# A change to a kernel

A Trainium2 kernel in raw Bass. Each change is traced through the code before it is run; then its result is given, and at the end why.

## The inputs

From the reference program:

~~~python
D_MODEL = 1024
BATCH = 1
SEQ = 512
DEPTH = 1
CHUNK = 64
Q_BLOCK = 128
MIX_WIDTH = D_MODEL
CONV_CH = MIX_WIDTH // 2
CONV_K = 31
N_HEADS = 8
V_HEAD_DIM = (MIX_WIDTH - CONV_CH) // N_HEADS
QK_NOPE_DIM = 64
QK_ROPE_DIM = 32
QK_HEAD_DIM = QK_NOPE_DIM + QK_ROPE_DIM
Q_LORA_RANK = D_MODEL // 4
KV_LORA_RANK = D_MODEL // 8
ROPE_THETA = 10000.0
IN_WIDTH = 2 * CONV_CH + Q_LORA_RANK + KV_LORA_RANK + QK_ROPE_DIM
N_GROUPS = 4
EXPERTS_PER_GROUP = 8
N_EXPERTS = N_GROUPS * EXPERTS_PER_GROUP
TOP_K = 2
D_EXPERT = D_MODEL // 4
EPS = 1e-6
DEPTH_2 = 2
HEAD_DIM = 64
SWA_Q_HEADS = 8
SWA_KV_HEADS = 2
SWA_G = SWA_Q_HEADS // SWA_KV_HEADS
DSA_Q_HEADS = 8
DSA_KV_HEADS = 1
DSA_G = DSA_Q_HEADS // DSA_KV_HEADS
IDX_HEADS = 8
IDX_DIM = 32
TOPK_MAX = 256
WINDOW = 128
BLOCK = 128
PLE_DIM = 256
MIX_WIDTH_2 = (SWA_Q_HEADS + DSA_Q_HEADS) * HEAD_DIM
D_FF = -(-(8 * D_MODEL) // (3 * 256)) * 256
DN_ALPHA = (2 * DEPTH_2) ** 0.25
DN_BETA = (8 * DEPTH_2) ** -0.25
NEG = -1e30
def setup_inputs(seed=0):
    out = dict(first_inputs(seed))
    for name, value in second_inputs(seed + 1).items():
        if name != "x":
            out[name + "_2"] = value
    return out
def setup_inputs(seed=0):
    import zlib
    import numpy as np
    out = dict(_drawn_inputs(seed))
    spreads = {}
    factors = {'b_ada': 4.89,
     'norm_mix': 8.0,
     'conv_b': 8.0,
     'conv_ln_g': 8.0,
     'conv_ln_b': 8.0,
     'q_a_norm': 8.0,
     'kv_a_norm': 8.0,
     'q_norm': 8.0,
     'k_norm': 8.0,
     'norm_ffn': 7.461,
     'b_group': 64.0,
     'b_expert': 8.0,
     'attn_sinks_2': 8.0,
     'idx_k_g_2': 64.0,
     'idx_k_b_2': 64.0}
    for name, (base, spread) in spreads.items():
        noise = np.random.default_rng([zlib.crc32(name.encode()), seed]).standard_normal(out[name].shape)
        drawn = base * np.exp(spread * noise) if base else spread * noise
        out[name] = __import__('jax').numpy.asarray(drawn.astype(out[name].dtype))
    for name, factor in factors.items():
        out[name] = (out[name] * factor).astype(out[name].dtype)
    return out
~~~

## The kernel

This version passes the check below. Parts that the changes do not touch are left out, as marked.

~~~python
from contextlib import ExitStack
import numpy as np
# ... lines 3 to 9 stand in the diff
S, D = 512, 1024
T, C8 = S // P, D // P
CONV, TAPS = 512, 31
# ... lines 13 to 16 left out
QR, KR = D // 4, D // 8
# ... lines 18 to 22 left out
FE = D // 4
# ... lines 24 to 26 left out
FF = 2816
FC = FF // P
PLE = 256
# ... lines 30 to 34 left out
SLOT = C8 * 2 * FE + 2 * D
XCOLS = 2 * S + P
ROUNDS = S // P
ARENA = 53200
# ... lines 39 to 44 stand in the diff
TURNED = [("qi", 0), ("qi", 1), ("ki", 0), ("ka", 0), ("ka", 1), ("qa", 0), ("qa", 1), ("qa", 2), ("qa", 3),
          ("kb", 0), ("qb", 0), ("qb", 1), ("qb", 2), ("qb", 3)]
UNITS = [(kind, t, h) for kind in "ab" for t in range(T) for h in range(8)]
TAKEN = -3e38
PICKS = KTOP // 8
class Banks:
    def __init__(self, before=None):
        self.before = before or [0] * 8
# ... lines 53 to 55 left out
    def take(self, key, bank=None, among=8):
        if bank is None:
            bank = self.next % among
            self.next = bank + 1
        self.where[key] = (bank, self.uses[bank])
        self.uses[bank] += 1
class Chain:
    def __init__(self, eng, sem):
        self.eng, self.sem, self.n = eng, sem, 0
# ... lines 65 to 67 left out
    def settle(self):
        self.eng.wait_ge(self.sem, self.n)
# ... lines 70 to 72 left out
    def restart(self):
        self.eng.sem_clear(self.sem)
# ... lines 75 to 91 left out
        for half in range(2):
# ... lines 93 to 112 left out
        for half in range(2):
# ... lines 114 to 124 left out
def plan_layer(before):
    b = Banks(before)
    for t in range(T):
        for half in range(2):
# ... lines 129 to 151 left out
    for t in range(T):
        for half in range(2):
            b.take(("mix", t, half))
        if t:
            for half in range(2):
                b.take(("x1T", t - 1, half))
# ... lines 158 to 160 left out
        for half in range(2):
            b.take(("pp", t, half))
    for half in range(2):
        b.take(("x1T", T - 1, half))
    for t in range(T):
        for half in range(2):
            b.take(("pg", t, half))
    for t in range(T):
# ... lines 169 to 178 stand in the diff
            if dt == BF16:
                ap = arena[:, off:off + n // 2].bitcast(BF16)
            elif dt == I32:
                ap = ap.bitcast(I32)
            if len(shape) == 2:
                return ap.rearrange("p (a b) -> p a b", a=shape[0])
            if len(shape) == 3:
                return ap.rearrange("p (a b c) -> p a b c", a=shape[0], b=shape[1])
            if len(shape) == 4:
                return ap.rearrange("p (a b c d) -> p a b c d", a=shape[0], b=shape[1], c=shape[2])
            return ap
        cursor = [0]
        def new(*shape, dt=F32):
            o = cursor[0]
            n = int(np.prod(shape))
            cursor[0] += (n + 1) // 2 if dt == BF16 else n
            cursor[0] += cursor[0] % 2
            return at(o, *shape, dt=dt)
        def sem(name):
            return ctx.enter_context(nc.semaphore(name))
        bank = [ctx.enter_context(nc.psum_tensor(f"bank{n}", [P, 512], F32)) for n in range(8)]
# ... lines 200 to 241 left out
        end_small, cursor[0] = cursor[0], first_small
# ... lines 243 to 255 left out
        lrs = new(T)
        assert cursor[0] <= end_small
# ... lines 258 to 263 stand in the diff
        base = cursor[0]
        rt0 = base
        ada_w = [at(base, C8, 512), at(base + 4096, C8, 512)]
        w_out = at(base, C8, D)
        off = base + 8192
# ... lines 269 to 303 left out
        H0 = cursor[0] - C8 * S - T * D
# ... lines 305 to 312 left out
        off = base + 4 * SLOT
# ... lines 314 to 351 left out
        dest = route(2, T, 2, dt=I32)
        slots_f = route(P)
        slots_i = route(P, dt=I32)
        idx_now = route(4, dt=I32)
        offB = base
        rest = IN2 - (IN2 - QI)
        w_in2 = [at(offB + C8 * rest, C8, IN2 - QI)]
        o = offB
# ... lines 360 to 362 left out
        assert FC * S <= C8 * rest
        o = offB
        turned = {}
        for key in TURNED[3:]:
            turned[key] = at(o, S)
            o += S
# ... lines 369 to 389 stand in the diff
            o += S
        IX = at(o, 3, S)
# ... lines 392 to 394 left out
        O2 = at(H0, 2, T, 512)
# ... lines 396 to 402 left out
        class Use:
# ... lines 404 to 412 left out
            def read(self, eng, key, i=0):
                n, u = self.b.where[key]
                eng.wait_ge(bank_full[n], self.b.before[n] + u + 1 + i * self.b.uses[n])
                return bank[n]
            def free(self, ins, key):
                ins.then_inc(bank_free[self.b.where[key][0]], 1)
            def evacuated(self, eng, key, i=0):
                n, u = self.b.where[key]
                eng.wait_ge(bank_free[n], self.b.before[n] + u + 1 + i * self.b.uses[n])
# ... lines 422 to 426 left out
        u2 = Use(b2)
        class Sig:
            def __init__(self, name, per):
                self.sem, self.per, self.n = sem(name), per, 0
            def inc(self, ins):
                ins.then_inc(self.sem, 1)
                self.n += 1
            def wait(self, eng, layer, k):
                eng.wait_ge(self.sem, layer * self.per + k)
# ... lines 436 to 443 left out
        s_apart = sem("apart")
# ... lines 445 to 508 left out
        d_pg = sem("w_pg_loaded")
        d_sm = sem("layer_small_loaded")
        d_ln1 = sem("ln1_loaded")
# ... lines 512 to 518 stand in the diff
        s_w1 = sem("second_rows_weighted")
        y_ix = Sig("index_scores_added", 3 * IXH)
        y_sel = Sig("selected", 3)
        y_neg = Sig("negated_max2", 64)
        y_pv = Sig("values_weighted2", 56)
        y_sinkd = Sig("sink_differences", T)
        y_sinke = Sig("sink_exponentials", T)
        y_mst = Sig("ln1_stats", T)
        y_mrs = Sig("ln1_rstd", T)
        y_x1 = Sig("ln1_done", T)
        y_ple = Sig("ple_done", 2 * T)
# ... lines 530 to 535 stand in the diff
        s_cmb = sem("combine_own")
        s_out = sem("out_stored")
        link_pe, link_dve, link_act, link_pool = sem("pe_own"), sem("dve_own"), sem("act_own"), sem("pool_own")
        slot_table = nc.dram_tensor("slot_table", (NE * S, 1), F32, kind="Internal").ap()
        sorted_rows = nc.dram_tensor("sorted_rows", (2 * S, D), F32, kind="Internal").ap()
        expert_rows = nc.dram_tensor("expert_rows", (2 * S, D), F32, kind="Internal").ap()
        block = ctx.enter_context(nc.Block())
        SMALL = 0
        def apart(eng):
            eng.sem_inc(s_apart, 1)
# ... lines 546 to 548 left out
        def weighted2(eng, n, l):
            kind, t, h = UNITS[n]
            if h == 7:
# ... lines 552 to 557 stand in the diff
            def load_ada(j):
                if j >= 2:
                    u1.evacuated(sp, ("ada", j - 2))
# ... lines 561 to 578 left out
            def load_expert(n, s, pre_use):
                sp.wait_ge(m_y, pre_use)
                for k, w in enumerate(("w_gate_e", "w_up_e")):
                    sp.dma_start(ring[s][:, :, k], i[w][0][bass.ds(n, 1)].rearrange("a (p c) n -> (a p) c n", c=C8)).then_inc(s_w[s], 16)
                sp.dma_start(ring_d[s], i["w_down_e"][0][bass.ds(n, 1)].rearrange("a (p c) n -> (a p) c n", c=2)).then_inc(s_w[s], 16)
# ... lines 584 to 610 left out
            with sp.Fori(0, LAYERS) as l:
                def of(name):
                    return i[name][bass.ds(l, 1)]
                def load_in(j):
                    a, b = IN_CUTS[j]
                    sp.dma_start(w_in2[j], of("w_in_2").rearrange("a (p c) n -> (a p) c n", c=C8)[:, :, a:b]).then_inc(d_in2[j], 16)
# ... lines 617 to 619 left out
                sp.dma_start(sinks, of("attn_sinks_2").rearrange("a n -> (a n)").partition_broadcast(P)).then_inc(d_sm, 16)
                sp.dma_start(ix_g, of("idx_k_g_2").rearrange("a n -> (a n)").partition_broadcast(P)).then_inc(d_sm, 16)
                sp.dma_start(ix_b, of("idx_k_b_2").rearrange("a n -> (a n)").partition_broadcast(P)).then_inc(d_sm, 16)
                sp.wait_ge(a_free, l + 1)
                apart(sp)
# ... lines 625 to 627 left out
                apart(sp)
                sp.dma_start(w_o2, of("w_o_2").rearrange("a (m p) n -> (a p) m n", p=P)).then_inc(d_o2, 16)
                u2.read(sp, ("s",) + UNITS[0], l)
                apart(sp)
                sp.dma_start(lnG, of("ln1_g_2").rearrange("a n -> (a n)").partition_broadcast(P)).then_inc(d_ln1, 16)
                sp.dma_start(lnB, of("ln1_b_2").rearrange("a n -> (a n)").partition_broadcast(P)).then_inc(d_ln1, 16)
                u2.read(sp, ("oT", 0), l)
                apart(sp)
                sp.dma_start(p_in, of("p_2").rearrange("l b (t p) n -> (l b p) t n", p=P)).then_inc(d_pp, 16)
                sp.dma_start(w_pp, of("w_pp_2").rearrange("a (c p) n -> (a p) c n", p=P)).then_inc(d_pp, 16)
                sp.dma_start(w_pg, of("w_pg_2").rearrange("a (p c) n -> (a p) c n", c=C8)).then_inc(d_pg, 16)
                u2.read(sp, ("mix", T - 1, 1), l)
# ... lines 640 to 646 stand in the diff
                y_x1.wait(sp, l, T)
                apart(sp)
                sp.dma_start(lnG, of("ln2_g_2").rearrange("a n -> (a n)").partition_broadcast(P)).then_inc(d_ln2, 16)
                sp.dma_start(lnB, of("ln2_b_2").rearrange("a n -> (a n)").partition_broadcast(P)).then_inc(d_ln2, 16)
# ... lines 651 to 659 stand in the diff
            sp.wait_ge(s_out, 16 * T)
        small = [
            (freqs, i["freqs"].partition_broadcast(P)),
# ... lines 663 to 676 left out
            (gate_a, i["b_ada"][0, 2 * D:3 * D].partition_broadcast(P)),
# ... lines 678 to 682 left out
        def _(pool):
            own = Chain(pool, link_pool)
            for k, (dst, src) in enumerate(small):
                pool.dma_start(dst, src, allow_slow_non_contiguous=True).then_inc(s_small, 16)
# ... lines 687 to 736 left out
            with pool.Fori(0, n_rounds) as r:
                with pool.Fori(0, NE // 4) as it:
                    own.restart()
                    for s in range(4):
                        n = r * NE + it * 4 + s
                        pool.wait_ge(m_st[s], SCATTERED + 16 * (r * (NE // 4) + it))
                        own.link(pool.tensor_copy(idx_now[:, s:s + 1], slots_i[:, bass.ds((it * 4 + s) * ROUNDS + r, 1)]))
                        pool.wait_ge(m_ya, n + 1 + CREDIT)
                        pool.wait_ge(m_yb, n + 1 + CREDIT)
# ... lines 746 to 756 left out
            with pool.Fori(0, LAYERS) as l:
                own.restart()
                y_kst.wait(pool, l, 1)
# ... lines 760 to 762 left out
                for t in range(T):
                    rstd_of(t, lambda: y_mst.wait(pool, l, t + 1), y_mrs.inc)
                for t in range(T):
                    rstd_of(t, lambda: y_est.wait(pool, l, t + 1), y_ers.inc)
        @block.scalar
        def _(act):
            own = Chain(act, link_act)
            act.wait_ge(s_c, 16)
            act.activation(c_silu, c_in, ACT.Silu).then_inc(s_silu, 1)
            act.wait_ge(s_x, 16 * T)
            for t in range(T):
                act.activation(HT[:, t * 2:t * 2 + 2], X[:, t], ACT.Square, accum_out=ss[:, t:t + 1]).then_inc(s_ss, 1)
# ... lines 775 to 840 left out
            for m in range(MC):
                act.wait_ge(s_cnorm, m + 1)
                act.activation(mixT[:, m], DW[:, m], ACT.Silu, bias=cln_b[:, m:m + 1], scale=cln_g[:, m:m + 1]).then_inc(s_yconv, 1)
# ... lines 844 to 859 left out
            act.sem_inc(m_silu, CREDIT)
            act.sem_inc(m_atc, CREDIT)
            act.sem_inc(m_yb, CREDIT)
            def silu(n, s):
                act.wait_ge(m_gu, n + 1 + CREDIT)
                act.wait_ge(m_a, n - 2 + 1 + CREDIT)
                act.activation(SG[:, s % 2], bank[s % 2][:, 0:FE], ACT.Silu).then_inc(m_silu, 1)
            def copy_at(n, s):
                act.wait_ge(m_at, n + 1 + CREDIT)
                act.wait_ge(m_y, n - 2 + 1 + CREDIT)
                act.copy(AT[:, s % 2], bank[2 + s % 2][:, 0:2 * P].rearrange("p (c m) -> p c m", c=2)).then_inc(m_atc, 1)
            def copy_y(n, it, s):
                act.wait_ge(m_y, n + 1 + CREDIT)
                act.wait_ge(m_st[s], SCATTERED + 16 * it)
                act.copy(Y[:, s, 512:], bank[5 + 2 * (s % 2)][:]).then_inc(m_yb, 1)
            act.wait_ge(s_rounds, 1)
            n_rounds = act.value_load(rounds[0:1, 0:1], min_val=1, max_val=ROUNDS)
            with act.Fori(0, n_rounds) as r:
                with act.Fori(0, NE // 4) as it:
                    n = r * NE + it * 4
                    for s in range(4):
                        silu(n + s, s)
                        if s:
                            copy_y(n + s - 1, r * (NE // 4) + it, s - 1)
                        copy_at(n + s, s)
                    copy_y(n + 3, r * (NE // 4) + it, 3)
            for t in range(T):
# ... lines 887 to 892 stand in the diff
                    a, b = IN_CUTS[j]
                    ps = u2.read(act, ("in", t, j), l)
                    u2.free(act.copy(PJ[:, t, a:b], ps[:, 0:b - a]), ("in", t, j))
                def take_turned(key, dst):
                    ps = u2.read(act, key, l)
                    u2.free(act.copy(dst, ps[:]), key)
                def take_tile(kind, t):
                    for half in range(2):
# ... lines 901 to 906 stand in the diff
                    take_in(t, 1)
                for key in TURNED[:3]:
                    take_turned(key, turned[key])
                n = 0
                for t in range(1, T):
                    for h in range(IXH):
                        if n >= 2:
                            y_ix.wait(act, l, n - 1)
# ... lines 915 to 922 left out
                def take_pt(n):
# ... lines 924 to 927 left out
                    ps = u2.read(act, ("pT", kind, t, h), l)
                    u2.free(act.copy(PT2[:, n % 3, 0:w], ps[:, 0:w]), ("pT", kind, t, h))
                for n, (kind, t, h) in enumerate(UNITS):
                    w = width(n)
                    kk = 0 if kind == "a" else 1
                    y_neg.wait(act, l, n + 1)
                    if n >= 3:
                        u2.evacuated(act, ("pT",) + UNITS[n - 3], l)
# ... lines 936 to 940 left out
                    if kind == "a" and h == 7:
                        y_sinkd.wait(act, l, t + 1)
                        y_sinke.inc(act.activation(es2[:, t], es2[:, t], ACT.Exp))
                for n in (len(UNITS) - 2, len(UNITS) - 1):
# ... lines 945 to 958 stand in the diff
                        if n >= 2:
                            y_ple.wait(act, l, n - 1)
                        ps = u2.read(act, ("pg", t, half), l)
                        u2.free(act.activation(SF[:, n % 2], ps[:], ACT.Sigmoid), ("pg", t, half))
# ... lines 963 to 974 stand in the diff
            dve.wait_ge(s_silu, 1)
            dve.tensor_copy(c_wide, c_silu.unsqueeze(2).broadcast_to([P, C8, P])).then_inc(s_cw, 1)
            dve.wait_ge(s_small, SMALL)
            own.link(dve.tensor_copy(pos, pos_i))
            def angles(cos, sin, blk, f0, n):
                for t in range(T):
                    own.mark(dve.tensor_scalar(sin[:, t], freqs[:, f0:f0 + n], pos[:, blk, t:t + 1], None, ALU.mult))
                own.settle()
                own.link(dve.tensor_scalar(cos, sin, 1 / (2 * np.pi), ROUND, ALU.mult, ALU.add))
                own.link(dve.tensor_scalar(cos, cos, -ROUND, None, ALU.add))
                for part in TWO_PI:
                    own.link(dve.scalar_tensor_tensor(sin, cos, -part, sin, ALU.mult, ALU.add))
# ... lines 987 to 989 left out
                own.mark(dve.tensor_scalar(cos, cos, float(np.pi / 2), None, ALU.add))
# ... lines 991 to 1081 left out
            def weighted(eng, n):
# ... lines 1083 to 1085 left out
                else:
                    eng.wait_ge(s_pv, t * (NH - 1) + h + 1)
# ... lines 1088 to 1097 left out
                u1.free(dve.tensor_copy(PT[:, n % 3, 0:(t + 1) * P], ps[:, 0:(t + 1) * P]), ("pT", t, h))
# ... lines 1099 to 1124 left out
            for t in range(T):
                if t:
                    dve.wait_ge(s_x1, t)
                for half in range(2):
                    cs = slice(512 * half, 512 * half + 512)
                    ps = u1.read(dve, ("mix", t, half))
                    u1.free(dve.tensor_tensor(xtmp[:, half], ps[:], gate_a[:, cs], ALU.mult), ("mix", t, half))
                for half in range(2):
                    cs = slice(512 * half, 512 * half + 512)
# ... lines 1134 to 1164 left out
            dve.tensor_tensor(gexp, GL, wide(ered[:, :, 0], NG), ALU.subtract).then_inc(s_gdiff, 1)
# ... lines 1166 to 1175 left out
            dve.tensor_tensor(ered[:, :, 4], ered[:, :, 2], ered[:, :, 1], ALU.subtract).then_inc(s_ediff, 1)
# ... lines 1177 to 1220 left out
            dve.sem_inc(m_a, CREDIT)
            dve.sem_inc(m_ya, CREDIT)
            dve.sem_inc(m_xw, CREDIT)
            u1.all_evacuated(dve, [("xsT", g, c) for g in range(2) for c in range(C8)])
            dve.wait_ge(s_pad, 1)
            def window(e, s):
                w0 = dve.value_load(win[0:1, bass.ds(e, 1)], min_val=0, max_val=2 * S)
                dve.tensor_copy(XW[s % 2], XsT[:, :, bass.ds(w0, P)]).then_inc(m_xw, 1)
            def product(n, s):
                dve.wait_ge(m_silu, n + 1 + CREDIT)
                dve.wait_ge(m_at, n - 2 + 1 + CREDIT)
                dve.tensor_tensor(A[:, s % 2], SG[:, s % 2], bank[s % 2][:, FE:], ALU.mult).then_inc(m_a, 1)
                window(n + 2, s)
            def copy_ya(n, it, s):
                dve.wait_ge(m_y, n + 1 + CREDIT)
                dve.wait_ge(m_st[s], SCATTERED + 16 * it)
                dve.tensor_copy(Y[:, s, 0:512], bank[4 + 2 * (s % 2)][:]).then_inc(m_ya, 1)
# ... lines 1238 to 1249 left out
            def stats(t):
                for half in range(2):
                    own.mark(dve.bn_stats(bst[:, t, half], X[:, t, 512 * half:512 * half + 512]))
                own.settle()
                return dve.bn_aggr(bag[:, t], bst[:, t])
            def normalise(t, gain, shift, rstd_ready):
                own.link(dve.scalar_tensor_tensor(X[:, t], X[:, t], bag[:, t, 0:1], gain, ALU.subtract, ALU.mult))
                rstd_ready()
                return dve.scalar_tensor_tensor(X[:, t], X[:, t], lrs[:, t:t + 1], shift, ALU.mult, ALU.add)
            for t in range(T):
# ... lines 1260 to 1264 left out
                stats(t).then_inc(s_mean, 1)
                dve.wait_ge(s_mean, t + 1)
# ... lines 1267 to 1272 stand in the diff
                dve.wait_ge(d_sm, 48 * (l + 1))
                own.mark(dve.tensor_scalar(nsinks, sinks, -1.0, None, ALU.mult))
                own.settle()
                def rotate(src, dst, cos, sin, heads, half, copies=1):
# ... lines 1277 to 1281 left out
                    own.settle()
                    for n in range(copies):
                        for k, op, lo in ((0, ALU.subtract, 0), (2, ALU.add, half)):
                            ins = dve.tensor_tensor(dst[n][:, :, :, lo:lo + half], r[k], r[k + 1], op)
                            if n < copies - 1 or lo == 0:
                                own.mark(ins)
                    y_rot.inc(ins)
                    own.settle()
# ... lines 1290 to 1303 left out
                y_kst.wait(dve, l, 1)
# ... lines 1305 to 1307 left out
                y_rot.wait(dve, l, 1)
                y_krs.wait(dve, l, 1)
# ... lines 1310 to 1316 left out
                for t in range(1, T):
                    w = (t + 1) * P
                    for h in range(IXH):
# ... lines 1320 to 1323 left out
                        else:
                            y_ix.wait(dve, l, n)
# ... lines 1326 to 1328 left out
                    y_ix.wait(dve, l, n)
# ... lines 1330 to 1342 left out
                y_rot.wait(dve, l, 2)
                rotate(heads_of(KA, 2, HD), [KD[:, :, :, n] for n in range(2)], c32, s32, 2, 32, copies=2)
                y_rot.wait(dve, l, 3)
# ... lines 1346 to 1350 left out
                y_rot.wait(dve, l, 4)
                rotate(heads_of(KB, 1, HD), [KBD[:, :, n:n + 1] for n in range(2)], c32, s32, 1, 32, copies=2)
                y_rot.wait(dve, l, 5)
                qb = heads_of(QB, 8, HD)
                rotate(qb, [qb], c32, s32, 8, 32)
                def row_max(n):
# ... lines 1357 to 1366 left out
                    if kind == "a" and h == 7:
                        y_neg.wait(dve, l, n + 1)
                        y_sinkd.inc(dve.tensor_tensor(es2[:, t], nmx2[:, 0, t], sinks, ALU.add))
                def take_o(kind, t):
                    kk = 0 if kind == "a" else 1
                    u2.evacuated(dve, ("s", kind, t, 7), l)
                    if kind == "a":
                        y_sinke.wait(dve, l, t + 1)
# ... lines 1375 to 1379 left out
                for n in range(len(UNITS) + 3):
                    if n < len(UNITS):
                        row_max(n)
                    if n < PICKS:
                        pick(2 * PICKS + n)
# ... lines 1385 to 1390 stand in the diff
                        cs = slice(512 * half, 512 * half + 512)
                        ps = u2.read(dve, ("mix", t, half), l)
                        u2.free(dve.scalar_tensor_tensor(X[:, t, cs], X[:, t, cs], ALPHA, ps[:], ALU.mult, ALU.add), ("mix", t, half))
                    u2.all_evacuated(dve, [("mix", t, half) for half in range(2)], l)
# ... lines 1395 to 1400 stand in the diff
                        u2.evacuated(dve, ("pg", t, half), l)
                        cs = slice(512 * half, 512 * half + 512)
                        y_ple.inc(dve.tensor_tensor(PLB[:, t, cs], PLB[:, t, cs], SF[:, n % 2], ALU.mult))
                        n += 1
# ... lines 1405 to 1417 stand in the diff
                for t in range(T):
                    for half in range(2):
                        cs = slice(512 * half, 512 * half + 512)
                        ps = u2.read(dve, ("dn", t, half), l)
                        u2.free(dve.tensor_tensor(X[:, t, cs], X[:, t, cs], ps[:], ALU.add), ("dn", t, half))
                    u2.all_evacuated(dve, [("dn", t, half) for half in range(2)], l)
                    y_est.inc(stats(t))
                    y_est.wait(dve, l, t + 1)
                    normalise(t, lnG, lnB, lambda: y_ers.wait(dve, l, t + 1)).then_inc(layer_in, 1)
        @block.tensor
        def _(pe):
# ... lines 1429 to 1481 left out
            for t in range(T):
                ts = slice(t * P, (t + 1) * P)
# ... lines 1484 to 1579 left out
            for x in (m_gu, m_at, m_y):
                pe.sem_inc(x, CREDIT)
# ... lines 1582 to 1584 left out
            def gate_up(n, it, s):
                pe.wait_ge(m_xw, n + 1 + CREDIT)
                pe.wait_ge(s_w[s], 48 * (it + 1))
                pe.wait_ge(m_a, n - 2 + 1 + CREDIT)
# ... lines 1589 to 1591 left out
            def turn_a(n, s):
                pe.wait_ge(m_a, n + 1 + CREDIT)
                pe.wait_ge(m_atc, n - 2 + 1 + CREDIT)
# ... lines 1595 to 1597 left out
            def down(n, s):
                pe.wait_ge(m_atc, n + 1 + CREDIT)
                pe.wait_ge(m_ya, n - 2 + 1 + CREDIT)
                pe.wait_ge(m_yb, n - 2 + 1 + CREDIT)
# ... lines 1602 to 1617 left out
            pe.wait_ge(m_y, n_rounds * NE + CREDIT)
            pe.sem_inc(b_free, 1)
            pe.sem_inc(a_free, 1)
            pe.sem_inc(f_g, CREDIT)
            with pe.Fori(0, LAYERS) as l:
# ... lines 1623 to 1649 left out
                def turn_heads(keys):
                    for kind, j in keys:
                        order, piece = source[kind]
                        y_rot.wait(pe, l, order)
# ... lines 1654 to 1668 left out
                def scores(n):
# ... lines 1670 to 1674 left out
                    if kind == "b" and t and h == 0:
                        y_sel.wait(pe, l, t)
# ... lines 1677 to 1717 left out
                for t in range(T):
                    for half in range(2):
                        ps = u2.begin(pe, ("mix", t, half), l)
                        for m in range(C8):
                            ins = pe.matmul(ps[:], HT[:, m, t * P:(t + 1) * P], w_o2[:, m, 512 * half:512 * half + 512], start=m == 0, stop=m == C8 - 1)
                        u2.full(ins, ("mix", t, half))
                    if t:
                        y_x1.wait(pe, l, t)
                        tile("x1T", t - 1)
                pe.wait_ge(d_pp, 32 * (l + 1))
                for c in range(2):
                    turn2(("plT", c), [p_in[:, t, c * P:(c + 1) * P] for t in range(T)])
                u2.all_evacuated(pe, [("plT", c) for c in range(2)], l)
                for t in range(T):
                    for half in range(2):
                        ps = u2.begin(pe, ("pp", t, half), l)
                        for c in range(2):
                            ins = pe.matmul(ps[:], pT[:, c, t * P:(t + 1) * P], w_pp[:, c, 512 * half:512 * half + 512], start=c == 0, stop=c == 1)
# ... lines 1736 to 1770 stand in the diff
                        y_dn.inc(ins)
_OUTS = [((1, 512, 1024), "float32")]
def kernel(**inputs):
# ... lines 1774 to 1776 left out
    arrays = {k: np.ascontiguousarray(v) for k, v in inputs.items()}
    arrays["freqs"] = np.concatenate([THETA ** (-np.arange(n) / n) for n in (16, 32)]).astype(np.float32)
    ins = {k: nc.dram_tensor(k, a.shape, mybir.dt.from_np(a.dtype), kind="ExternalInput").ap() for k, a in arrays.items()}
    out = nc.dram_tensor("y", (1, S, D), F32, kind="ExternalOutput").ap()
    build(nc, ins, out)
    return run_bass_kernel_spmd(nc, [arrays], core_ids=[0]).results[0]["y"]
~~~

## The check

Each version is built for the chip and then run in the instruction-level simulator with its race detector on. The run must end, and the outputs must be finite and agree with the reference within bounds. A version can fail by a data race, a semaphore race, a deadlock, NaN or inf, wrong values, a read of memory that it has not written, or a refusal by the build. The simulator fills memory that was never written with NaN and refuses most reads of bytes that still belong to an earlier tile.

## Change 1, to the kernel above

~~~diff
--- before.py
+++ after.py
@@ -3,7 +3,7 @@
 import concourse.bass as bass
 from concourse import mybir
 P = 128
-F32, BF16, I32 = mybir.dt.float32, mybir.dt.bfloat16, mybir.dt.int32
+F32, F32R, BF16, I32 = mybir.dt.float32, mybir.dt.float32r, mybir.dt.bfloat16, mybir.dt.int32
 ALU = mybir.AluOpType
 ACT = mybir.ActivationFunctionType
 AX = mybir.AxisListType.X
@@ -39,6 +39,7 @@
 CREDIT = 4
 THETA = 10000.0
 TWO_PI = [6.28125, 0.0019350051879882812, 3.0199159819567e-07]
+DN_SLOTS = 6
 ROUND = 12582912.0
 QA, KA, VA, QB, KB, VB, QI, KI, WI = 0, 512, 640, 768, 1280, 1344, 1408, 1664, 1696
 IN_CUTS = [(QI, IN2), (QA, KA), (KA, QB), (QB, KB), (KB, QI)]
@@ -169,10 +170,24 @@
         for half in range(2):
             b.take(("dn", t, half), bank=2 * t + half)
     return b
+def split_product(pe, ps, x, w, start, stop):
+    xh, xl = x
+    wh, wl = w
+    pe.matmul(ps, xh, wh, start=start, stop=False)
+    pe.matmul(ps, xh, wl, start=False, stop=False)
+    return pe.matmul(ps, xl, wh, start=False, stop=stop)
 def build(nc, i, out, stop=None):
     ctx = ExitStack()
     with ctx:
         arena = ctx.enter_context(nc.sbuf_tensor("arena", [P, ARENA], F32))
+        origin = nc.sbuf_base - 4 * ARENA
+        def part(name, off, *shape, dt=F32R):
+            ap = nc.alloc_sbuf_tensor_at(name, [P, int(np.prod(shape))], dt, offset=origin + 4 * off)[:]
+            if len(shape) == 2:
+                return ap.rearrange("p (a b) -> p a b", a=shape[0])
+            if len(shape) == 3:
+                return ap.rearrange("p (a b c) -> p a b c", a=shape[0], b=shape[1])
+            return ap
         def at(off, *shape, dt=F32):
             n = int(np.prod(shape))
             ap = arena[:, off:off + n]
@@ -258,6 +273,7 @@
         cursor[0] = end_small
         gate_a = new(D)
         gate_f = new(D)
+        cursor[0] += -cursor[0] % 8
         X = new(T, D)
         H = new(T, D)
         HT = new(C8, S)
@@ -369,21 +385,33 @@
         Pr2 = at(o, 3, S)
         PT2 = at(o + 3 * S, 3, S)
         assert o + 6 * S <= offB + C8 * rest
+        pg_hi = part("w_pg_hi", offB, C8, D)
+        p_in = at(offB + C8 * D, T, PLE)
+        w_pp = at(offB + C8 * D + T * PLE, 2, D)
+        assert C8 * D + T * PLE + 2 * D <= C8 * rest
+        pT = at(offB + C8 * rest, 2, S)
         aT = at(offB, FC, S)
+        gu_lo = [part("gate_up_lo0", offB + C8 * rest, 2, C8, P), part("gate_up_lo1", H0, 2, C8, P)]
+        HT_hi = part("ht_hi", H0 + T * D, C8, S)
+        a_hi = [part(f"product_hi{n}", H0 + 2 * D + n * S, S) for n in range(2)]
+        a_lo = [part(f"product_lo{n}", H0 + 3 * D + n * S, S) for n in range(2)]
         o = offB + C8 * IN2
         w_o2 = at(o, C8, D)
+        gu_hi = [part(f"gate_up_hi{n}", o + 4 * D + n * 2 * D, 2, C8, P) for n in range(2)]
+        dn_hi1, dn_lo1 = part("down_hi1", o + 4 * D, D), part("down_lo1", o + 5 * D, D)
         lnin_g = at(o, D)
         lnin_b = at(o + D, D)
-        gu = [at(o + n * 2 * D, 2, C8, P) for n in range(2)]
+        gu = [part(f"gate_up_whole{n}", o + n * 2 * D, 2, C8, P, dt=F32) for n in range(2)]
         o += C8 * D
         PJ = at(o, T, IN2)
-        p_in = at(o, T, PLE)
-        pT = at(o + T * PLE, 2, S)
-        w_pp = at(o + T * PLE + 2 * S, 2, D)
-        SF = at(o + T * PLE + 2 * S + 2 * D, 2, S)
+        HT_lo = part("ht_lo", o, C8, S)
+        SF = at(o + C8 * S, 2, S)
         o += T * IN2
-        w_pg = at(o, C8, D)
-        w_dn = at(o, 8, D)
+        w_pg = part("w_pg_whole", o, C8, D, dt=F32)
+        pg_lo = part("w_pg_lo", o, C8, D)
+        w_dn = part("down_whole", o, DN_SLOTS, D, dt=F32)
+        dn_hi = [part("down_hi0", o + DN_SLOTS * D, D), dn_hi1]
+        dn_lo = [part("down_lo0", o + (DN_SLOTS + 1) * D, D), dn_lo1]
         assert o + C8 * D <= ARENA, o + C8 * D
         for key in TURNED[:3]:
             turned[key] = at(o, S)
@@ -512,7 +540,7 @@
         d_ln2 = sem("ln2_loaded")
         d_pp = sem("ple_loaded")
         d_gu = [sem("gate_up_loaded0"), sem("gate_up_loaded1")]
-        d_dn = [sem(f"w_down_loaded{n}") for n in range(8)]
+        d_dn = [sem(f"w_down_loaded{n}") for n in range(DN_SLOTS)]
         y_kst = Sig("key_stats", 1)
         y_krs = Sig("key_rstd", 1)
         y_rot = Sig("rotated", 6)
@@ -530,6 +558,13 @@
         y_est = Sig("ln2_stats", T)
         y_ers = Sig("ln2_rstd", T)
         y_dn = Sig("down_chunk_used", FC - 1)
+        y_xhi = Sig("x1_high_parts", 2 * T)
+        y_ghi = Sig("w_pg_high_parts", C8)
+        y_glo = Sig("w_pg_low_parts", C8)
+        y_dhi = Sig("down_high_parts", FC)
+        y_dlo = Sig("down_low_parts", FC)
+        f_hi = sem("ff_high_parts")
+        f_lo = sem("ff_low_parts")
         f_g = sem("ff_gate_up_done")
         f_s = sem("ff_silu_done")
         f_a = sem("ff_product_done")
@@ -552,6 +587,9 @@
                 u2.read(eng, ("o", kind, t), l)
             else:
                 y_pv.wait(eng, l, n - n // 8 + 1)
+        def down_loaded(eng, f, l):
+            per = (FC - 1 - f % DN_SLOTS) // DN_SLOTS + 1
+            eng.wait_ge(d_dn[f % DN_SLOTS], 16 * per * l + 16 * (f // DN_SLOTS + 1))
         @block.sync
         def _(sp):
             sp.dma_start(c_in, i["c"].rearrange("b (p c) -> (b p) c", c=C8)).then_inc(s_c, 16)
@@ -640,7 +678,7 @@
                 apart(sp)
                 with sp.Fori(0, FC // 2) as it:
                     for s in range(2):
-                        sp.wait_ge(f_g, l * FC + it * 2 + s - 2 + 1 + CREDIT)
+                        sp.wait_ge(f_lo, l * FC + it * 2 + s - 2 + 1 + CREDIT)
                         for k in range(2):
                             sp.dma_start(gu[s][:, k], of("w_gu_2").rearrange("a (p c) (k f n) -> k f (a p) c n", c=C8, k=2, n=P)
                                          [k, bass.ds(it * 2 + s, 1)].rearrange("f p c n -> (f p) c n")).then_inc(d_gu[s], 16)
@@ -651,9 +689,10 @@
                 u2.read(sp, ("pg", T - 1, 1), l)
                 apart(sp)
                 for f in range(FC):
-                    if f >= 8:
-                        y_dn.wait(sp, l, f - 8 + 1)
-                    sp.dma_start(w_dn[:, f % 8], of("w_down_2").rearrange("a (f p) n -> f (a p) n", p=P)[f]).then_inc(d_dn[f % 8], 16)
+                    if f >= DN_SLOTS:
+                        y_dlo.wait(sp, l, f - DN_SLOTS + 1)
+                        apart(sp)
+                    sp.dma_start(w_dn[:, f % DN_SLOTS], of("w_down_2").rearrange("a (f p) n -> f (a p) n", p=P)[f]).then_inc(d_dn[f % DN_SLOTS], 16)
             for t in range(T):
                 sp.wait_ge(layer_in, LAYERS * T + t + 1)
                 sp.dma_start(out[0, t * P:(t + 1) * P], X[:, t]).then_inc(s_out, 16)
@@ -887,6 +926,7 @@
                 act.wait_ge(s_yin[t], 16)
                 act.activation(Yin[:, t, 1], Yin[:, t, 1], ACT.Copy, scale=wts[:, t, 1:2]).then_inc(s_w1, 1)
             act.sem_inc(f_s, CREDIT)
+            act.sem_inc(f_hi, CREDIT)
             with act.Fori(0, LAYERS) as l:
                 own.restart()
                 def take_in(t, j):
@@ -901,6 +941,27 @@
                         ps = u2.read(act, (kind, t, half), l)
                         u2.free(act.copy(HT[:, 4 * half:4 * half + 4, t * P:(t + 1) * P], ps[:].rearrange("p (c m) -> p c m", c=4)),
                                 (kind, t, half))
+                def split_x1(t):
+                    for half in range(2):
+                        ps = u2.read(act, ("x1T", t, half), l)
+                        y_xhi.inc(act.copy(HT_hi[:, 4 * half:4 * half + 4, t * P:(t + 1) * P], ps[:].rearrange("p (c m) -> p c m", c=4)))
+                def gate_up_high(it, s):
+                    n = l * FC + it * 2 + s
+                    act.wait_ge(d_gu[s], 32 * (l * (FC // 2) + it + 1))
+                    act.wait_ge(f_g, n - 2 + 1 + CREDIT)
+                    act.copy(gu_hi[s], gu[s]).then_inc(f_hi, 1)
+                def ff_silu(it, s):
+                    n = l * FC + it * 2 + s
+                    act.wait_ge(f_g, n + 1 + CREDIT)
+                    act.wait_ge(f_a, n - 2 + 1 + CREDIT)
+                    act.activation(SF[:, s], bank[2 * s][:], ACT.Silu).then_inc(f_s, 1)
+                def down_high(f):
+                    down_loaded(act, f, l)
+                    if f >= 2:
+                        y_dn.wait(act, l, f - 2 + 1)
+                    act.copy(dn_hi[f % 2], w_dn[:, f % DN_SLOTS])
+                    act.wait_ge(f_a, l * FC + f + 1 + CREDIT)
+                    y_dhi.inc(act.copy(a_hi[f % 2], aT[:, f]))
                 for t in range(T):
                     take_tile("xT", t)
                     take_in(t, 0)
@@ -945,14 +1006,20 @@
                     take_pt(n)
                 for j in range(C8):
                     take_turned(("oT", j), HT[:, j])
-                for t in range(T - 1):
-                    take_tile("x1T", t)
+                split_x1(0)
+                act.wait_ge(d_pg, 16 * (l + 1))
+                apart(act)
+                for c in range(C8):
+                    y_ghi.inc(act.copy(pg_hi[:, c], w_pg[:, c]))
+                for t in range(1, T - 1):
+                    split_x1(t)
                 for c in range(2):
                     take_turned(("plT", c), pT[:, c])
                 for t in range(T):
                     for half in range(2):
                         take_turned(("pp", t, half), PLB[:, t, 512 * half:512 * half + 512])
-                take_tile("x1T", T - 1)
+                split_x1(T - 1)
+                gate_up_high(0, 0)
                 n = 0
                 for t in range(T):
                     for half in range(2):
@@ -963,12 +1030,18 @@
                         n += 1
                 y_ple.wait(act, l, n)
                 apart(act)
-                with act.Fori(0, FC // 2) as it:
-                    for s in range(2):
-                        n = l * FC + it * 2 + s
-                        act.wait_ge(f_g, n + 1 + CREDIT)
-                        act.wait_ge(f_a, n - 2 + 1 + CREDIT)
-                        act.activation(SF[:, s], bank[2 * s][:], ACT.Silu).then_inc(f_s, 1)
+                with act.Fori(0, FC // 2 - 1) as it:
+                    gate_up_high(it, 1)
+                    ff_silu(it, 0)
+                    gate_up_high(it + 1, 0)
+                    ff_silu(it, 1)
+                gate_up_high(FC // 2 - 1, 1)
+                ff_silu(FC // 2 - 1, 0)
+                for f in range(2):
+                    down_high(f)
+                ff_silu(FC // 2 - 1, 1)
+                for f in range(2, FC):
+                    down_high(f)
         @block.vector
         def _(dve):
             own = Chain(dve, link_dve)
@@ -1267,6 +1340,7 @@
                 dve.wait_ge(s_lnin, 32)
                 normalise(t, lnin_g, lnin_b, lambda: dve.wait_ge(s_lnr, t + 1)).then_inc(layer_in, 1)
             dve.sem_inc(f_a, CREDIT)
+            dve.sem_inc(f_lo, CREDIT)
             own.settle()
             with dve.Fori(0, LAYERS) as l:
                 own.restart()
@@ -1385,6 +1459,25 @@
                     if n >= 4 and (n - 3) % 8 == 0:
                         take_o(*UNITS[n - 4][:2])
                 take_o("b", T - 1)
+                def split_x1(t):
+                    for half in range(2):
+                        ps = u2.read(dve, ("x1T", t, half), l)
+                        y_xhi.wait(dve, l, 2 * t + half + 1)
+                        place = (slice(None), slice(4 * half, 4 * half + 4), slice(t * P, (t + 1) * P))
+                        u2.free(dve.tensor_tensor(HT_lo[place], ps[:].rearrange("p (c m) -> p c m", c=4), HT_hi[place].bitcast(F32), ALU.subtract),
+                                ("x1T", t, half))
+                def gate_up_low(it, s):
+                    dve.wait_ge(f_hi, l * FC + it * 2 + s + 1 + CREDIT)
+                    dve.tensor_tensor(gu_lo[s], gu[s], gu_hi[s].bitcast(F32), ALU.subtract).then_inc(f_lo, 1)
+                def ff_product(it, s):
+                    n = l * FC + it * 2 + s
+                    dve.wait_ge(f_s, n + 1 + CREDIT)
+                    dst = aT[:, bass.ds(it * 2 + s, 1)].rearrange("p a n -> p (a n)")
+                    dve.tensor_tensor(dst, SF[:, s], bank[2 * s + 1][:], ALU.mult).then_inc(f_a, 1)
+                def down_low(f):
+                    y_dhi.wait(dve, l, f + 1)
+                    dve.tensor_tensor(dn_lo[f % 2], w_dn[:, f % DN_SLOTS], dn_hi[f % 2].bitcast(F32), ALU.subtract)
+                    y_dlo.inc(dve.tensor_tensor(a_lo[f % 2], aT[:, f], a_hi[f % 2].bitcast(F32), ALU.subtract))
                 dve.wait_ge(d_ln1, 32 * (l + 1))
                 for t in range(T):
                     for half in range(2):
@@ -1395,6 +1488,14 @@
                     y_mst.inc(stats(t))
                     y_mst.wait(dve, l, t + 1)
                     y_x1.inc(normalise(t, lnG, lnB, lambda: y_mrs.wait(dve, l, t + 1)))
+                    if t:
+                        split_x1(t - 1)
+                    if t == T - 2:
+                        for c in range(C8):
+                            y_ghi.wait(dve, l, c + 1)
+                            y_glo.inc(dve.tensor_tensor(pg_lo[:, c], w_pg[:, c], pg_hi[:, c].bitcast(F32), ALU.subtract))
+                split_x1(T - 1)
+                gate_up_low(0, 0)
                 n = 0
                 for t in range(T):
                     for half in range(2):
@@ -1405,13 +1506,20 @@
                 y_ple.wait(dve, l, n)
                 for t in range(T):
                     own.mark(dve.scalar_tensor_tensor(X[:, t], X[:, t], ALPHA, PLB[:, t], ALU.mult, ALU.add))
-                with dve.Fori(0, FC // 2) as it:
-                    for s in range(2):
-                        n = l * FC + it * 2 + s
-                        dve.wait_ge(f_s, n + 1 + CREDIT)
-                        dve.tensor_tensor(aT[:, bass.ds(it * 2 + s, 1)].rearrange("p a n -> p (a n)"), SF[:, s], bank[2 * s + 1][:],
-                                          ALU.mult).then_inc(f_a, 1)
-                u2.read(dve, ("dn", T - 1, 1), l)
+                own.settle()
+                with dve.Fori(0, FC // 2 - 1) as it:
+                    gate_up_low(it, 1)
+                    ff_product(it, 0)
+                    gate_up_low(it + 1, 0)
+                    ff_product(it, 1)
+                gate_up_low(FC // 2 - 1, 1)
+                ff_product(FC // 2 - 1, 0)
+                for f in range(2):
+                    down_low(f)
+                ff_product(FC // 2 - 1, 1)
+                for f in range(2, FC):
+                    down_low(f)
+                y_dlo.wait(dve, l, FC)
                 dve.sem_inc(a_free, 1)
                 own.settle()
                 dve.wait_ge(d_ln2, 32 * (l + 1))
@@ -1736,35 +1844,39 @@
                         u2.full(ins, ("pp", t, half))
                 y_x1.wait(pe, l, T)
                 tile("x1T", T - 1)
-                pe.wait_ge(d_pg, 16 * (l + 1))
+                y_glo.wait(pe, l, C8)
                 u2.all_evacuated(pe, [("x1T", t, half) for t in range(T) for half in range(2)], l)
                 for t in range(T):
                     for half in range(2):
                         ps = u2.begin(pe, ("pg", t, half), l)
                         for c in range(C8):
-                            ins = pe.matmul(ps[:], HT[:, c, t * P:(t + 1) * P], w_pg[:, c, 512 * half:512 * half + 512], start=c == 0, stop=c == C8 - 1)
+                            ts, cs = slice(t * P, (t + 1) * P), slice(512 * half, 512 * half + 512)
+                            ins = split_product(pe, ps[:], (HT_hi[:, c, ts], HT_lo[:, c, ts]), (pg_hi[:, c, cs], pg_lo[:, c, cs]),
+                                                c == 0, c == C8 - 1)
                         u2.full(ins, ("pg", t, half))
                 u2.all_evacuated(pe, [("pg", t, half) for t in range(T) for half in range(2)], l)
                 apart(pe)
                 with pe.Fori(0, FC // 2) as it:
                     for s in range(2):
                         n = l * FC + it * 2 + s
-                        pe.wait_ge(d_gu[s], 32 * (l * (FC // 2) + it + 1))
+                        pe.wait_ge(f_lo, n + 1 + CREDIT)
                         pe.wait_ge(f_a, n - 2 + 1 + CREDIT)
                         for k in range(2):
                             for c in range(C8):
-                                ins = pe.matmul(bank[2 * s + k][:], gu[s][:, k, c], HT[:, c], start=c == 0, stop=c == C8 - 1)
+                                ins = split_product(pe, bank[2 * s + k][:], (gu_hi[s][:, k, c], gu_lo[s][:, k, c]),
+                                                    (HT_hi[:, c], HT_lo[:, c]), c == 0, c == C8 - 1)
                         ins.then_inc(f_g, 1)
                 pe.wait_ge(f_a, l * FC + FC + CREDIT)
                 pe.sem_inc(b_free, 1)
                 for f in range(FC):
-                    pe.wait_ge(d_dn[f % 8], 16 * ((FC - 1 - f % 8) // 8 + 1) * l + 16 * (f // 8 + 1))
+                    y_dlo.wait(pe, l, f + 1)
                     for t in range(T):
                         for half in range(2):
                             key = ("dn", t, half)
                             ps = u2.begin(pe, key, l) if f == 0 else bank[b2.where[key][0]]
-                            ins = pe.matmul(ps[:], aT[:, f, t * P:(t + 1) * P], w_dn[:, f % 8, 512 * half:512 * half + 512],
-                                            start=f == 0, stop=f == FC - 1)
+                            ts, cs = slice(t * P, (t + 1) * P), slice(512 * half, 512 * half + 512)
+                            ins = split_product(pe, ps[:], (a_hi[f % 2][:, ts], a_lo[f % 2][:, ts]), (dn_hi[f % 2][:, cs], dn_lo[f % 2][:, cs]),
+                                                f == 0, f == FC - 1)
                             if f == FC - 1:
                                 u2.full(ins, key)
                     if f < FC - 1:
~~~

### Trace

1. The hunks in order.
 - `F32R` and `DN_SLOTS = 6` are added.
 - `split_product` issues three matmuls per term; `part` allocates named tensors at arena offsets.
 - X is aligned to 8 floats.
 - New overlays: `pg_hi`, `p_in`, `w_pp` and `pT` moved, `gu_lo`, `HT_hi`, `a_hi`, `a_lo`, `gu_hi`, `dn_hi1`, `dn_lo1`, `HT_lo`, `SF` moved, `pg_lo` on `w_pg`, `dn_hi[0]`, `dn_lo[0]`.
 - `d_dn` shrinks to 6; `y_xhi`, `y_ghi`, `y_glo`, `y_dhi`, `y_dlo`, `f_hi`, `f_lo` appear.
 - SP waits on `f_lo` and `y_dlo`.
 - ACT makes high parts, DVE makes low parts, PE multiplies the parts.
 - `a_free` is raised after `y_dlo` instead of after a read of the last `dn` bank.

2. Space, in floats. `rest` = 1408, so `C8 * rest` = 11264. `pg_hi` 8192 + `p_in` 1024 + `w_pp` 2048 = 11264, exactly the assert. `gu_lo[0]` and `pT` start at 11264; `C8 * IN2` = 13632 leaves 2368, against 2048 and 1024. `HT_lo` 4096 + `SF` 1024 = 5120, under `T * IN2` = 6816. `gu` takes 0..4D of the `w_o2` area, `gu_hi` 4D..8D. Slots 0..5 plus `dn_hi[0]`, `dn_lo[0]` fill 8D. In H: `gu_lo[1]` 0..2D, `a_hi` 2D..3D, `a_lo` 3D..4D. Offsets are multiples of 8 after the alignment line. The arena is 212800 bytes, unchanged, and within about 208 KiB (212992). Growth is at most 7 floats; the slack under the ARENA assert depends on left-out lines.

3. Are operands legal? The matmul operands are float32r tensors written by `act.copy` or `dve.tensor_tensor` under their own names. Vector subtractions read the high part via `.bitcast(F32)`. In `split_x1` only `ps` is in PSUM, so the one-PSUM-input rule holds. Matmul outputs are 512 fp32 columns, one bank. `start` is true on only the first of the chain's matmuls, so no bank is cleared twice within a group.

4. Can `pg_hi` or `p_in` overwrite live attention data? SP loads `p_in` after `u2.read(sp, ("oT", 0), l)`; PE issues `oT` after all score and value matmuls, and the Trainium skill's PSUM page states that matmuls complete in program order. The turned keys, `Pr2` and `PT2` are dead by then. ACT writes `pg_hi` after `d_pg`, loaded later still.

5. `split_x1`: ACT reads the bank, raises `y_xhi`; DVE waits `2 * t + half + 1`, subtracts and frees the bank. ACT order is t = 0, 1, 2, 3, so counts 1..8 match. ACT and DVE never hold one bank together. `HT_hi` columns of t replace mix operands of the same t, consumed before `x1T` t.

6. Does moving the free to DVE deadlock PE? Round robin gives `x1T` 2 the banks of `x1T` 0, freed by DVE at t = 1, before DVE needs mix 2. `pp` 0 takes the banks of `x1T` 1, freed at t = 2; `pp` 2 those of `x1T` 2, freed at t = 3. ACT finishes splits 1 and 2 before taking `pp`. The `y_ghi` wait at t = 2 needs only ACT's copies after `d_pg`, which SP loads without waiting for DVE's mix. No cycle.

7. `pg_lo` is written in place over `w_pg` after `y_ghi` c + 1, so ACT's read precedes it. PE waits `y_glo` = 8 and all `x1T` evacuations, whose increments sit on the `HT_lo` writes.

8. `gu_lo[0]` shares bytes with `pT`. DVE's `gate_up_low(0, 0)` follows `split_x1(T - 1)`, which needs `x1T` 3; PE issues that after every `pp` matmul. `gu_lo[1]` at H0 is first written after the new `own.settle()`. PLB's address is left out; if it sits in H, its last read is settled by that line.

9. Gate-up counts, l = 0, credit 4. SP n = 0 needs `f_lo` 3, n = 1 needs 4, n = 2 needs 5, reached after low part 0. `gate_up_high` n = 0 needs `f_g` 3, n = 2 needs 5, after product 0, so `gu_hi[0]` and `gu_lo[0]` are free. PE n = 0 needs `f_lo` 5; n = 10 needs `f_lo` 15 and `f_a` 13; n = 21 needs `f_lo` 26 and `f_a` 24. `d_gu` waits are 32 per trip, with only one pair in flight on each `d_gu[s]`. ACT and DVE follow high 1, silu 0, high 2, silu 1 and the matching low and product; each wait points at earlier work. All three Fori orders cover n = 0..21.

10. Does `down_high(1)` destroy `gu_hi[0]`? `dn_hi1` is its first half. The preceding `ff_silu(FC // 2 - 1, 0)` waits for product 20, the last reader. `dn_lo1` follows by `y_dhi`. `dn_hi[0]` lies over `pg_lo`, consumed before gate-up.

11. Down slots: slot 0 gets f = 0, 6, 12, 18 and `per` = 4; slot 4 gets 4, 10, 16 and `per` = 3. The reload of f = 6 waits `y_dlo` 1, after both readers of slot 0. `down_high(f)` waits `y_dn` f - 1 for buffer reuse; f = 21 needs 20 of the 21 increments. In `down_low` the increment is on the second instruction only; the Trainium skill describes VectorE's and ScalarE's queues as strict FIFO, and the second write follows the first on the same pipe, whose next op waits for it to empty unless not held. The two start in the same quadrant, so it may be unheld: is the first then complete? It is the larger (1024 against 512 elements) but enters the pipe first, and the in-order pipe delivers its writes first. The same argument covers ACT's pair under `y_dhi`. DVE waits for ACT on each f, and PE waits on `y_dlo`.

12. Suspicion: `a_free` now rises before PE finishes the down product. `load_in` writes over `aT`, whose last readers are ACT and DVE, done at `y_dlo` 22. `b_free` covers `gu_lo[0]`, because it follows all gate-up products. The reload of `w_o2` overlays `dn_hi1` and `dn_lo1`, read by PE at f = 21. Between `a_free` and that load stand three left-out lines, then `apart(sp)`, which elsewhere follows a wait. The old layout also placed `lnin_g` there, read by DVE after `a_free`'s first increment, so a wait on `layer_in` or a later signal must stand there; for the next layer that would follow DVE's read of the finished `dn` banks.

13. The next layer's HT, PJ and turned writes follow PE's `xT`, after its down product. The removed `u2.read` of the last `dn` is replaced by the reads in the `dn` loop itself.

14. Weighed: all counted waits agree, and each new overlay has an ordering line. The riskiest access is `w_o2` over `dn_hi1`, closed by the wait implied before its load. Residual risk lies in hidden addresses and in builder treatment of the float32r aliases. The forecast is a pass, with products split finely enough to stay near fp32.

Verdict before the run: it passes the check (chance of passing: 77 in 100).

### Result

The version passed the check.

## Why change 1 passed

A near version read memory that it had not written, or went out of bounds:

~~~text
RuntimeError: Attempt to read data for sbuf tensor product_whole_50 (id: 8) accessed memory that's potentially conflicting with
  - arena (line 182, 
~~~

From that version to this one:

~~~diff
--- before.py
+++ after.py
@@ -392,5 +392,4 @@
         pT = at(offB + C8 * rest, 2, S)
         aT = at(offB, FC, S)
-        aT_whole = part("product_whole", offB, FC, S, dt=F32)
         gu_lo = [part("gate_up_lo0", offB + C8 * rest, 2, C8, P), part("gate_up_lo1", H0, 2, C8, P)]
         HT_hi = part("ht_hi", H0 + T * D, C8, S)
@@ -963,5 +962,5 @@
                     act.copy(dn_hi[f % 2], w_dn[:, f % DN_SLOTS])
                     act.wait_ge(f_a, l * FC + f + 1 + CREDIT)
-                    y_dhi.inc(act.copy(a_hi[f % 2], aT_whole[:, f]))
+                    y_dhi.inc(act.copy(a_hi[f % 2], aT[:, f]))
                 for t in range(T):
                     take_tile("xT", t)
@@ -1479,5 +1478,5 @@
                     y_dhi.wait(dve, l, f + 1)
                     dve.tensor_tensor(dn_lo[f % 2], w_dn[:, f % DN_SLOTS], dn_hi[f % 2].bitcast(F32), ALU.subtract)
-                    y_dlo.inc(dve.tensor_tensor(a_lo[f % 2], aT_whole[:, f], a_hi[f % 2].bitcast(F32), ALU.subtract))
+                    y_dlo.inc(dve.tensor_tensor(a_lo[f % 2], aT[:, f], a_hi[f % 2].bitcast(F32), ALU.subtract))
                 dve.wait_ge(d_ln1, 32 * (l + 1))
                 for t in range(T):
~~~

The near version broke at the final reads of `aT`. The change lays many tensors made by `part` over `arena`, and the near version's message shows that the simulator compares tensors by name as well as by bytes. That rule comes from the message and the stated check, not from a skill page.

`ff_product` writes through `dst = aT[:, bass.ds(it * 2 + s, 1)]`, an `arena` view. The near version read those bytes through `aT_whole = part("product_whole", offB, FC, S, dt=F32)`, and the run was refused: the read of `product_whole` conflicted with `arena`. The message does not name the reader. It is likely ACT's copy into `a_hi`, since `down_low` waits for `y_dhi` before its own read.

Here both `act.copy(a_hi[f % 2], aT[:, f])` and the subtraction into `a_lo` read `aT`, the name that wrote. ACT's wait on `f_a` orders the read after the product.

The other overlays keep the same pairing. `gu`, `w_pg` and `w_dn` are parts that the DMA fills and ACT and DVE read under that name. `pT`, `p_in`, `w_pp` and `SF` stay `arena` views. Each high and low part is written and read as itself, with `.bitcast(F32)` for the subtraction.

The trace in hindsight. Step 3 came nearest to the near version's fault: it notes that the matmul operands are written under their own names. Step 11 traces the down product but never asks under which name `aT` is read after `ff_product` writes it, and step 14 leaves the aliases as a residual risk, so the near fault is only partly closed.

Steps 4 and 12 rest on left-out lines, and step 8 on PLB's unprinted address. The wait that step 12 says "must stand there" is a guess, and so is step 11's claim that the in-order pipe delivers the first write first; no cited page states it. The result settles that the build took the float32r aliases and that the race detector accepted these orders. It settles nothing about step 11 on a chip.

To carry over. When a change lays separately named tensors over an existing buffer, check for each read that the bytes were last written under the same tensor name, as well as that a semaphore orders the two.
